# Block transpose of attention outputs via a DRAM scratch tile, with its step schedule and the MLP's first transpose

A Trainium2 kernel in Tile, reviewed for correctness before it was run.

## The reference

~~~python
import math
import jax
import jax.numpy as jnp
from jax import lax
import numpy as np
D_MODEL = 2048
BATCH = 1
SEQ = 256
DEPTH = 2
CHUNK = 128
EPS = 1e-6
D_FF = 4 * D_MODEL
N_RET_LAYERS = (DEPTH + 1) // 2
N_MLSTM_LAYERS = DEPTH // 2
RET_HEADS = D_MODEL // 256
RET_DK = D_MODEL // RET_HEADS
RET_QK = RET_HEADS * RET_DK
RET_V = 2 * D_MODEL
RET_DV = RET_V // RET_HEADS
RET_IN = 2 * RET_QK + 2 * RET_V
ROPE_BASE = 10000.0
ML_HEADS = 8
ML_QK = D_MODEL // 2
ML_DQK = ML_QK // ML_HEADS
ML_V = D_MODEL
ML_DV = ML_V // ML_HEADS
ML_IN = 2 * ML_QK + 2 * ML_V + 2 * ML_HEADS
GATE_SOFTCAP = 15.0
kernel_name = "hybrid_retention_mlstm_sqrelu_sandwich"
def rms_norm(x, g):
    xf = x.astype(jnp.float32)
    y = xf * lax.rsqrt(jnp.mean(xf * xf, axis=-1, keepdims=True) + EPS)
    return (y * g.astype(jnp.float32)).astype(x.dtype)
def rotary(t, cos, sin):
    t1, t2 = jnp.split(t, 2, axis=-1)
    return jnp.concatenate([t1 * cos - t2 * sin, t2 * cos + t1 * sin], axis=-1)
def to_chunks(t):
    b, s, h, d = t.shape
    return t.reshape(b, s // CHUNK, CHUNK, h, d).transpose(1, 0, 3, 2, 4)
def gate_chunks(t):
    b, s, h = t.shape
    return t.reshape(b, s // CHUNK, CHUNK, h).transpose(1, 0, 3, 2)
def from_chunks(t):
    nc, b, h, c, d = t.shape
    return t.transpose(1, 0, 3, 2, 4).reshape(b, nc * c, h, d)
def retention(h, w_in, w_out, cos, sin):
    b, s, _ = h.shape
    proj = h @ w_in
    q, k, v, g = jnp.split(proj, [RET_QK, 2 * RET_QK, 2 * RET_QK + RET_V], axis=-1)
    q = rotary(q.reshape(b, s, RET_HEADS, RET_DK).astype(jnp.float32), cos, sin)
    k = rotary(k.reshape(b, s, RET_HEADS, RET_DK).astype(jnp.float32), cos, sin) * (RET_DK ** -0.5)
    v = v.reshape(b, s, RET_HEADS, RET_DV).astype(jnp.float32)
    log_gamma = jnp.log1p(-jnp.power(2.0, -5.0 - jnp.arange(RET_HEADS, dtype=jnp.float32)))
    idx = jnp.arange(CHUNK, dtype=jnp.float32)
    rel = idx[:, None] - idx[None, :]
    decay = jnp.where(rel >= 0, jnp.exp(jnp.maximum(rel, 0.0) * log_gamma[:, None, None]), 0.0)
    xi = jnp.exp((idx + 1.0) * log_gamma[:, None])[..., None]
    zeta = jnp.exp((CHUNK - 1.0 - idx) * log_gamma[:, None])[..., None]
    g_chunk = jnp.exp(CHUNK * log_gamma)[:, None, None]
    def step(state, xs):
        qc, kc, vc = xs
        scores = jnp.einsum('bhnd,bhmd->bhnm', qc, kc) * decay
        inner = jnp.einsum('bhnm,bhme->bhne', scores, vc)
        cross = jnp.einsum('bhnd,bhde->bhne', qc, state) * xi
        new_state = state * g_chunk + jnp.einsum('bhmd,bhme->bhde', kc * zeta, vc)
        return new_state, inner + cross
    state0 = jnp.zeros((b, RET_HEADS, RET_DK, RET_DV), jnp.float32)
    _, y = lax.scan(step, state0, (to_chunks(q), to_chunks(k), to_chunks(v)))
    y = from_chunks(y)
    mu = jnp.mean(y, axis=-1, keepdims=True)
    var = jnp.mean(jnp.square(y - mu), axis=-1, keepdims=True)
    y = ((y - mu) * lax.rsqrt(var + EPS)).reshape(b, s, RET_V).astype(h.dtype)
    return (jax.nn.silu(g) * y) @ w_out
def mlstm(h, w_in, b_gate, norm_g, w_out):
    b, s, _ = h.shape
    proj = h @ w_in
    q, k, v, o, gates = jnp.split(
        proj, [ML_QK, 2 * ML_QK, 2 * ML_QK + ML_V, 2 * ML_QK + 2 * ML_V], axis=-1)
    gates = gates.astype(jnp.float32) + b_gate.astype(jnp.float32)
    gates = GATE_SOFTCAP * jnp.tanh(gates / GATE_SOFTCAP)
    i_log = gates[..., :ML_HEADS]
    f_log = jax.nn.log_sigmoid(gates[..., ML_HEADS:])
    q = q.reshape(b, s, ML_HEADS, ML_DQK).astype(jnp.float32)
    k = k.reshape(b, s, ML_HEADS, ML_DQK).astype(jnp.float32) * (ML_DQK ** -0.5)
    v = v.reshape(b, s, ML_HEADS, ML_DV).astype(jnp.float32)
    causal = jnp.tril(jnp.ones((CHUNK, CHUNK), dtype=bool))
    def step(carry, xs):
        c_st, n_st, m_st = carry
        qc, kc, vc, ic, fc = xs
        bcum = jnp.cumsum(fc, axis=-1)
        d_log = bcum[..., :, None] - bcum[..., None, :] + ic[..., None, :]
        d_log = jnp.where(causal, d_log, -jnp.inf)
        inter_log = bcum + m_st[..., None]
        m_out = jnp.maximum(inter_log, jnp.max(d_log, axis=-1))
        d_w = jnp.exp(d_log - m_out[..., None])
        inter_w = jnp.exp(inter_log - m_out)
        scores = jnp.einsum('bhnd,bhsd->bhns', qc, kc) * d_w
        num = jnp.einsum('bhns,bhse->bhne', scores, vc) \
            + inter_w[..., None] * jnp.einsum('bhnd,bhde->bhne', qc, c_st)
        den = jnp.sum(scores, axis=-1) + inter_w * jnp.einsum('bhnd,bhd->bhn', qc, n_st)
        h_out = num / jnp.maximum(jnp.abs(den), jnp.exp(-m_out))[..., None]
        b_tot = bcum[..., -1]
        w_log = b_tot[..., None] - bcum + ic
        m_new = jnp.maximum(b_tot + m_st, jnp.max(w_log, axis=-1))
        w_s = jnp.exp(w_log - m_new[..., None])
        carry_decay = jnp.exp(b_tot + m_st - m_new)
        kw = kc * w_s[..., None]
        c_new = carry_decay[..., None, None] * c_st + jnp.einsum('bhsd,bhse->bhde', kw, vc)
        n_new = carry_decay[..., None] * n_st + jnp.sum(kw, axis=2)
        return (c_new, n_new, m_new), h_out
    carry0 = (jnp.zeros((b, ML_HEADS, ML_DQK, ML_DV), jnp.float32),
              jnp.zeros((b, ML_HEADS, ML_DQK), jnp.float32),
              jnp.zeros((b, ML_HEADS), jnp.float32))
    _, y = lax.scan(step, carry0, (to_chunks(q), to_chunks(k), to_chunks(v),
                                   gate_chunks(i_log), gate_chunks(f_log)))
    y = from_chunks(y)
    y = y * lax.rsqrt(jnp.mean(y * y, axis=-1, keepdims=True) + EPS)
    y = (y.reshape(b, s, ML_V) * norm_g.astype(jnp.float32)).astype(h.dtype)
    return (y * jax.nn.sigmoid(o)) @ w_out
def sqrelu_mlp(h, w1, w2):
    return jnp.square(jax.nn.relu(h @ w1)) @ w2
def setup_inputs(seed: int = 0) -> dict:
    key = jax.random.key(seed)
    ks = jax.random.split(key, 12)
    f32 = jnp.float32
    x = jax.random.normal(ks[0], (BATCH, SEQ, D_MODEL), f32)
    positions = jnp.broadcast_to(jnp.arange(SEQ, dtype=jnp.int32), (BATCH, SEQ))
    norm_g = 1.0 + 0.05 * jax.random.normal(ks[1], (DEPTH, 4, D_MODEL), f32)
    ret_w_in = jax.random.normal(ks[2], (N_RET_LAYERS, D_MODEL, RET_IN), f32) * D_MODEL ** -0.5
    ret_w_out = jax.random.normal(ks[3], (N_RET_LAYERS, RET_V, D_MODEL), f32) * RET_V ** -0.5
    mlstm_w_in = jax.random.normal(ks[4], (N_MLSTM_LAYERS, D_MODEL, ML_IN), f32) * D_MODEL ** -0.5
    i_bias = 0.1 * jax.random.normal(ks[5], (N_MLSTM_LAYERS, ML_HEADS), f32)
    f_bias = jnp.linspace(3.0, 6.0, ML_HEADS, dtype=f32)[None, :] \
        + 0.1 * jax.random.normal(ks[6], (N_MLSTM_LAYERS, ML_HEADS), f32)
    mlstm_b_gate = jnp.concatenate([i_bias, f_bias], axis=-1)
    mlstm_norm_g = 1.0 + 0.05 * jax.random.normal(ks[7], (N_MLSTM_LAYERS, ML_V), f32)
    mlstm_w_out = jax.random.normal(ks[8], (N_MLSTM_LAYERS, ML_V, D_MODEL), f32) * ML_V ** -0.5
    mlp_w1 = jax.random.normal(ks[9], (DEPTH, D_MODEL, D_FF), f32) * D_MODEL ** -0.5
    mlp_w2 = jax.random.normal(ks[10], (DEPTH, D_FF, D_MODEL), f32) * D_FF ** -0.5
    return {"x": x, "positions": positions, "norm_g": norm_g,
            "ret_w_in": ret_w_in, "ret_w_out": ret_w_out,
            "mlstm_w_in": mlstm_w_in, "mlstm_b_gate": mlstm_b_gate,
            "mlstm_norm_g": mlstm_norm_g, "mlstm_w_out": mlstm_w_out,
            "mlp_w1": mlp_w1, "mlp_w2": mlp_w2}
def reference(x, positions, norm_g, ret_w_in, ret_w_out, mlstm_w_in, mlstm_b_gate,
              mlstm_norm_g, mlstm_w_out, mlp_w1, mlp_w2):
    inv_freq = jnp.power(ROPE_BASE, -jnp.linspace(0.0, 1.0, RET_DK // 2, dtype=jnp.float32))
    ang = positions.astype(jnp.float32)[..., None, None] * inv_freq
    cos, sin = jnp.cos(ang), jnp.sin(ang)
    for i in range(DEPTH):
        g = norm_g[i]
        h = rms_norm(x, g[0])
        if i % 2 == 0:
            j = i // 2
            y = retention(h, ret_w_in[j], ret_w_out[j], cos, sin)
        else:
            j = i // 2
            y = mlstm(h, mlstm_w_in[j], mlstm_b_gate[j], mlstm_norm_g[j], mlstm_w_out[j])
        x = x + rms_norm(y, g[1])
        y = sqrelu_mlp(rms_norm(x, g[2]), mlp_w1[i], mlp_w2[i])
        x = x + rms_norm(y, g[3])
    return x
_drawn_inputs = setup_inputs
def setup_inputs(seed=0):
    import zlib
    import numpy as np
    out = dict(_drawn_inputs(seed))
    spreads = {}
    factors = {}
    for name, (base, spread) in spreads.items():
        noise = np.random.default_rng([zlib.crc32(name.encode()), seed]).standard_normal(out[name].shape)
        drawn = base * np.exp(spread * noise) if base else spread * noise
        out[name] = jnp.asarray(drawn.astype(out[name].dtype))
    for name, factor in factors.items():
        out[name] = (out[name] * factor).astype(out[name].dtype)
    return out
~~~

## The kernel before

This version deadlocked:

~~~text
DeadlockException: Deadlock detected!
Tile zq_6695 (needed by I-6696, InstDMACopy from kernel.py::401) is waiting for a slot of tag 'z' of pool 'work' (bufs=2); all of that tag's slots are held by zb_6669, zb_6671.
If the tiles on a line above must be live at the same time, raise bufs= for their tag or give some of them another tag.
  line 983, in kernel: with tile.TileContext(nc) as tc:
~~~

Parts that the change does not touch are left out, as marked.

~~~python
from contextlib import ExitStack
import numpy as np
import concourse.bass as bass
import concourse.tile as tile
from concourse import mybir
from concourse.masks import make_identity
from concourse._compat import with_exitstack
F32 = mybir.dt.float32
F32R = mybir.dt.float32r
BF16 = mybir.dt.bfloat16
I32 = mybir.dt.int32
AF = mybir.ActivationFunctionType
ALU = mybir.AluOpType
AX = mybir.AxisListType
PSUM = bass.MemoryType.PSUM
P = 128
D = 2048
KT = D // P
S = 256
EPS = 1e-6
MAGIC = 12582912.0
TWO_PI = float(np.float32(2.0 * np.pi))
HALF = float(np.float32(0.49999997))
KA = 2
KB = 2 * KA
UN = 4 // KA
CE = KA * 512
KG = 4 * KA
SPLIT = 9
RAW = 4
# ... lines 31 to 34 left out
NV = 11
NG = 3
PACE = 1.5
X0 = 9
XN = 1
WARM = 14
EARLY = 4
RH, RV = 8, 4096
MV, MG = 2048, 6144
# ... lines 44 to 52 left out
def trunk(ctx, tc, x, xt, positions, gcols, grows, w_rqk, w_rvg, w_ro, w_mqk, w_mvo, w_mg, b_gate,
          mg_cols, w_mo, w1a, w1b, w2, inv_freq, decay, out):
    nc = tc.nc
    const = ctx.enter_context(tc.tile_pool(name="const", bufs=1))
    wp = ctx.enter_context(tc.tile_pool(name="wp", bufs=SPLIT))
    work = ctx.enter_context(tc.tile_pool(name="work", bufs=1))
    small = ctx.enter_context(tc.tile_pool(name="small", bufs=3))
    dram = ctx.enter_context(tc.tile_pool(name="dram", bufs=1, space=bass.MemoryType.DRAM))
    psA = ctx.enter_context(tc.tile_pool(name="psA", bufs=4, space=PSUM))
    psB = ctx.enter_context(tc.tile_pool(name="psB", bufs=4, space=PSUM))
    gc_0 = const.tile([P, KT], F32, name="gc_0")
    nc.scalar.dma_start(out=gc_0, in_=gcols[:, 0:KT])
    gc_sb = const.tile([P, 2, 4, KT], F32, name="gc_sb")
    nc.gpsimd.dma_start(out=gc_sb.rearrange("p a b k -> p (a b k)"), in_=gcols)
    ident = const.tile([P, P], F32, name="ident")
    make_identity(nc, ident)
    neg_half = const.tile([P, 4], F32, name="neg_half")
    nc.gpsimd.memset(neg_half, -0.5)
    ones = const.tile([P, 2, 2, 2], F32, name="ones")
    nc.gpsimd.memset(ones, 1.0)
    x_sb = const.tile([P, 2, D], F32, name="x_sb")
    yacc = const.tile([P, 2, D], F32, name="yacc")
    hT_room = const.tile([P, 128 + KT * 2 * S], F32R, name="hT")
    hT = hT_room[:, 72:72 + KT * 2 * S].rearrange("p (k s) -> p k s", s=2 * S)
    rs = const.tile([P, 2, 2], F32, name="rs")
    rrow = const.tile([P, S], F32, name="rrow")
    xt_sb = [work.tile([P, KT // 2, S], F32, tag="zT", name="xt_sb", bufs=2) for _ in range(2)]
    def load_xt(k0, k1, queue):
        queue.dma_start(out=xt_sb[k0 // 8][:, k0 % 8:(k1 - 1) % 8 + 1, :], in_=xt[:, k0:k1, :])
    def load_x(t, nb):
        sl = slice(nb * 512, (nb + 1) * 512)
        nc.sync.dma_start(out=x_sb[:, t, sl], in_=x[t * P:(t + 1) * P, sl])
    mg_sb = const.tile([P, KT], F32, name="mg_sb")
    nc.gpsimd.dma_start(out=mg_sb, in_=mg_cols)
    bg_sb = const.tile([8, 2], F32, name="bg_sb")
# ... lines 88 to 97 left out
    due = []
    def later(delay, fn):
        due.append((now[0] + delay, fn))
    def load_w(w):
        return lambda raw, queue: queue.dma_start(out=raw, in_=w)
    def mm_a(ps, xt, kt0, t, w, first, last, cols=slice(0, 512)):
        wh = w[0].rearrange("p (t c) -> p t c", c=512)
        wl = w[1].rearrange("p (t c) -> p t c", c=512)
        for i in range(KA):
            xh = xt[:, kt0 + i, t * P:(t + 1) * P]
            xl = xt[:, kt0 + i, S + t * P:S + (t + 1) * P]
            nc.tensor.matmul(ps, xh, wh[:, i, cols], start=first and i == 0, stop=False)
            nc.tensor.matmul(ps, xh, wl[:, i, cols], start=False, stop=False)
            nc.tensor.matmul(ps, xl, wh[:, i, cols], start=False, stop=last and i == KA - 1)
    def upper_b(ps, xt, kt0, wh, first, last):
        wh = wh.rearrange("p (t c) -> p t c", c=256)
        for i in range(KB):
            for j in range(2):
                nc.tensor.matmul(ps[j], wh[:, i, j * P:(j + 1) * P], xt[:, kt0 + i, :],
                                 start=first and i == 0, stop=last and i == KB - 1)
    def lower_b(ps, xt, kt0, wl):
        wl = wl.rearrange("p (t c) -> p t c", c=256)
# ... lines 120 to 126 left out
    def acc_tile():
        return psA.tile([P, 512], F32, tag="acc", name="acc")
# ... lines 129 to 186 left out
    def block_b(w, evac, between={}):
# ... lines 188 to 190 left out
        turns = (((0, 0),), ((0, 1), (1, 0)), ((1, 1), (1, 2), (1, 3)), ((0, 2), (0, 3)))
        for k, turn in enumerate(turns):
            used = sorted({c for _, c in turn})
            def go(ws, k=k, turn=turn, used=used):
                if not box:
                    box.extend([acc_tile(), acc_tile()])
                for low, c in turn:
                    w = ws[used.index(c)][low]
                    if low:
# ... lines 200 to 205 left out
            if k in between:
                step(lambda ws, f=between[k]: f())
    def out_slice(w, zt, first, between={}):
        for nb in range(4):
            box = {}
            for c in range(UN):
                i = chunk(load_w(w[nb, c]))
                def go(ws, nb=nb, c=c, box=box):
# ... lines 214 to 220 left out
                    for t in range(2):
                        dst = yacc[:, t, nb * 512:(nb + 1) * 512]
                        if first:
                            nc.scalar.copy(dst, box[t])
                        else:
# ... lines 226 to 229 left out
    def out_last(w, zt, layer, which, gcol, final):
        ids = [[chunk(load_w(w[nb, c])) for c in range(UN)] for nb in range(4)]
        state = {"ps": {}, "ss": {}}
        def finish(t, i, lo, hi):
            last = hi == D
            if last:
                pre = small.tile([P, 1], F32, tag="v", name="pre")
# ... lines 237 to 241 left out
            ss = state["ss"][t][:, i:i + 1]
            if not last:
                later(1, lambda: (square_sum(y, ss),
                                  nc.gpsimd.tensor_tensor(y, y, g, op=ALU.mult)))
            else:
                square_sum(y, ss)
                m = small.tile([P, 1], F32, tag="m", name="m")
                nc.vector.scalar_tensor_tensor(m, ss, 1.0 / D, pre, op0=ALU.mult, op1=ALU.add)
                r = small.tile([P, 1], F32, tag="r", name="r")
# ... lines 251 to 253 left out
        def piece(ts, i, lo, hi):
            nb, cols = lo // 512, slice(lo % 512, (hi - 1) % 512 + 1)
            for c in range(UN):
                def go(ws, c=c):
                    z = zt()
                    if lo == 0 and c == 0:
                        if 0 in ts:
                            load_rows(state, layer, which)
                        for t in ts:
                            state["ss"][t] = small.tile([P, 5], F32, tag="ss", name="ss")
                    for t in ts:
                        if c == 0:
                            state["ps"][t] = acc_tile()
                        mm_a(state["ps"][t][:, 0:hi - lo], z, KA * c, t, ws[0], c == 0, c == UN - 1, cols)
                    if c == UN - 1:
                        for t in ts:
# ... lines 270 to 278 left out
    def load_rows(state, layer, which):
        rows = []
        for i, tag in enumerate(("vh", "vb")):
            r = work.tile([P, 1032 if tag == "vh" else 1024], F32, tag=tag, name="rows")
# ... lines 283 to 290 left out
    def weigh(ps, w, j):
        pt = work.tile([P, 384], F32, tag="rs", name="pt")
        nc.vector.tensor_tensor(pt, ps, w, op=ALU.mult)
        h = work.tile([P, 384], F32R, tag="s%d" % j, name="pth")
        l = work.tile([P, 384], F32R, tag="s%d" % (2 + j), name="ptl")
        nc.scalar.copy(h, pt)
        nc.vector.tensor_tensor(l, pt, h.bitcast(F32), op=ALU.subtract)
        return h, l
    def mm_pv(ps, pt, sl, vh, vl, first, last):
        nc.tensor.matmul(ps, pt[0][:, sl], vh, start=first, stop=False)
        nc.tensor.matmul(ps, pt[0][:, sl], vl, start=False, stop=False)
        nc.tensor.matmul(ps, pt[1][:, sl], vh, start=False, stop=last)
    def warm_up():
        a = small.tile([P, 1], F32, tag="v", name="warm")
        nc.vector.memset(a, 0.0)
        nc.scalar.mul(a, a, 1.0)
        b = work.tile([P, 512], BF16, tag="rc", name="idle")
        nc.vector.memset(b, 0.0)
        ps = psA.tile([P, 512], F32, tag="acc", name="idle_ps")
        for _ in range(WARM):
            nc.tensor.matmul(ps, b[:, 0:P], b, start=True, stop=True)
    def square_sum(src, acc):
        junk = work.tile([P, 512], BF16, tag="rc", name="junk")
        nc.scalar.activation(junk[:, 0:src.shape[-1]], src, AF.Square, accum_out=acc)
    def rstd_many(ss, n, k):
        m = small.tile([P, k], F32, tag="mm", name="mm")
        nc.vector.tensor_scalar(m, ss, 1.0 / n, EPS, op0=ALU.mult, op1=ALU.add)
        r = small.tile([P, k], F32, tag="rm", name="rm")
        nc.gpsimd.tensor_tensor(r, m, neg_half[:, 0:k], op=ALU.pow)
        return r
    def rstd_of(ss, n, parts=4, out=None):
        v = small.tile([P, 1], F32, tag="v", name="v")
        if parts > 1:
            nc.vector.tensor_reduce(v, ss, axis=AX.X, op=ALU.add)
            ss = v
        m = small.tile([P, 1], F32, tag="m", name="m")
        nc.vector.tensor_scalar(m, ss, 1.0 / n, EPS, op0=ALU.mult, op1=ALU.add)
        if out is None:
            out = small.tile([P, 1], F32, tag="r", name="r")
        nc.gpsimd.tensor_tensor(out, m, neg_half[:, 0:1], op=ALU.pow)
        return out
    def residual(t, r, gcol, final):
        def add(nb):
            sl = slice(nb * 512, (nb + 1) * 512)
            if final and t and nb == 0:
                nc.scalar.mul(yacc[:, t, sl], yacc[:, t, sl], r)
                nc.gpsimd.tensor_tensor(x_sb[:, t, sl], yacc[:, t, sl], x_sb[:, t, sl], op=ALU.add)
            else:
                nc.vector.scalar_tensor_tensor(x_sb[:, t, sl], yacc[:, t, sl], r, x_sb[:, t, sl],
                                               op0=ALU.mult, op1=ALU.add)
        for nb in range(4):
            if final:
                add(nb)
            else:
                later(nb + t, lambda nb=nb: add(nb))
        if final:
            for i, nb in enumerate((1, 2, 3, 0)):
                sl = slice(nb * 512, (nb + 1) * 512)
                (nc.scalar if i % 2 else nc.sync).dma_start(out=out[t * P:(t + 1) * P, sl], in_=x_sb[:, t, sl])
        if not final:
            pre_norm(t, gcol, D1 if t else D0)
            if t == 0:
                held.update(range(now[0], now[0] + 5))
                slow.update(range(now[0] + 5, now[0] + 15))
    def pre_norm(t, gcol, delays):
        for nb in range(4):
            later(delays[nb], lambda nb=nb: turn_x(t, nb, gcol))
        later(delays[4], lambda: norm(t))
    def turn_x(t, nb, gcol):
        transpose_split(x_sb[:, t, nb * 512:(nb + 1) * 512], hT, 4 * nb, t, gcol)
    def norm(t):
        ss = small.tile([P, 4], F32, tag="ss2", name="ss2")
        for nb in range(4):
            later(nb, lambda nb=nb: square_sum(x_sb[:, t, nb * 512:(nb + 1) * 512], ss[:, nb:nb + 1]))
        def finish():
            rstd_of(ss, D, out=rs[:, t, 0:1])
            nc.gpsimd.tensor_scalar(rs[:, t, 1:2], rs[:, t, 0:1], 0.5, None, op0=ALU.mult)
        later(5, finish)
    def row_scale():
        ps = psB.tile([P, S], F32, tag="b", name="rr")
        for t in range(2):
            nc.tensor.matmul(ps[:, t * P:(t + 1) * P], rs[:, t, 0:1].broadcast_to([P, P]), ident,
                             start=True, stop=True)
        nc.scalar.copy(rrow, ps)
    def transpose_split(src, dst, kt0, t, gcol=None):
        ps = psB.tile([P, 4, P], F32, tag="b", name="tr")
        for i in range(4):
            nc.tensor.transpose(ps[:, i, :], src[:, i * P:(i + 1) * P], ident)
        hs = slice(t * P, (t + 1) * P)
        ls = slice(S + t * P, S + (t + 1) * P)
        if gcol is None:
            h = dst[:, kt0:kt0 + 4, hs]
            nc.scalar.copy(h, ps)
            nc.vector.tensor_tensor(dst[:, kt0:kt0 + 4, ls], ps, h.bitcast(F32), op=ALU.subtract)
        else:
            for i in range(4):
                nc.scalar.mul(dst[:, kt0 + i, hs], ps[:, i, :], gcol[:, kt0 + i:kt0 + i + 1])
            for i in range(4):
                h = dst[:, kt0 + i, hs]
                g = gcol[:, kt0 + i:kt0 + i + 1]
                nc.vector.scalar_tensor_tensor(dst[:, kt0 + i, ls], ps[:, i, :], g, h.bitcast(F32),
                                               op0=ALU.mult, op1=ALU.subtract)
    def turn_blocks(src, dst, kt0, t, gcol=None):
        b = work.tile([P, 512], F32, tag="z", name="zb", bufs=2)
        nc.vector.transpose(b.rearrange("p (m k c) -> p k m c", m=4, c=32),
                            src.rearrange("p (k m c) -> p k m c", m=4, c=32))
        def place():
            q = work.tile([P, 512], F32, tag="z", name="zq", bufs=2)
            for i in range(4):
                cols = slice(P * i, P * i + P)
                nc.sync.dma_start(out=q[:, cols].rearrange("(m a) f -> a m f", a=32),
                                  in_=b[32 * i:32 * i + 32].rearrange("a (m f) -> a m f", m=4))
            later(2, lambda: parts(q.rearrange("p (i k c) -> p k i c", k=4, c=32)))
        def parts(q):
            def part(k, lo):
                return dst[:, k, lo + t * P:lo + t * P + P].rearrange("p (i c) -> p i c", c=32)
            for i in range(4):
                if gcol is None:
                    nc.scalar.copy(part(kt0 + i, 0), q[:, i])
                else:
                    nc.scalar.mul(part(kt0 + i, 0), q[:, i], gcol[:, i:i + 1])
            for i in range(4):
                h = part(kt0 + i, 0).bitcast(F32)
                if gcol is None:
                    nc.vector.tensor_tensor(part(kt0 + i, S), q[:, i], h, op=ALU.subtract)
                else:
                    nc.vector.scalar_tensor_tensor(part(kt0 + i, S), q[:, i], gcol[:, i:i + 1], h,
                                                   op0=ALU.mult, op1=ALU.subtract)
        later(1, place)
    def z_tile():
        return work.tile([P, 4, 2 * S], F32R, tag="zT", name="zT", bufs=2)
    cos = const.tile([P, S], F32, name="cos")
    sin = const.tile([P, S], F32, name="sin")
    inv = small.tile([P, 1], F32, tag="inv", name="inv", bufs=1)
    nc.gpsimd.dma_start(out=inv, in_=inv_freq)
    pos_i = work.tile([P, S], I32, tag="z", name="pos_i", bufs=2)
    nc.gpsimd.dma_start(out=pos_i, in_=positions.partition_broadcast(P))
    def make_rotary():
        def tmp(nm):
            tag = {"ang": "s0", "al": "s2", "acc": "s3", "rnd": "q", "frac": "rs"}[nm]
            return work.tile([P, S], F32, tag=tag, name=nm)
        ang = tmp("ang")
        nc.vector.tensor_copy(ang, pos_i)
        nc.vector.tensor_scalar(ang, ang, inv, None, op0=ALU.mult)
        ahr = work.tile([P, S], F32R, tag="s1", name="ahr")
        nc.vector.tensor_copy(ahr, ang)
        ah = ahr.bitcast(F32)
        al = tmp("al")
        nc.vector.tensor_tensor(al, ang, ah, op=ALU.subtract)
        p = inv_two_pi_parts(5)
        acc = tmp("acc")
        rnd = tmp("rnd")
        nc.vector.tensor_scalar(acc, ah, p[4], None, op0=ALU.mult)
        for src, c in ((al, p[3]), (ah, p[3]), (al, p[2])):
            nc.vector.scalar_tensor_tensor(acc, src, c, acc, op0=ALU.mult, op1=ALU.add)
        frac = tmp("frac")
        def fold(src, c):
            nc.vector.tensor_scalar(rnd, src, c, MAGIC, op0=ALU.mult, op1=ALU.add)
            nc.vector.tensor_scalar(rnd, rnd, MAGIC, None, op0=ALU.subtract)
            nc.vector.scalar_tensor_tensor(frac, src, c, rnd, op0=ALU.mult, op1=ALU.subtract)
            nc.vector.tensor_tensor(acc, acc, frac, op=ALU.add)
        def angle(dst, shift):
            if shift:
                nc.vector.tensor_scalar(acc, acc, shift, None, op0=ALU.add)
            nc.vector.tensor_scalar(rnd, acc, MAGIC, None, op0=ALU.add)
            nc.vector.tensor_scalar(rnd, rnd, MAGIC, None, op0=ALU.subtract)
            nc.vector.tensor_tensor(frac, acc, rnd, op=ALU.subtract)
            nc.vector.tensor_scalar(frac, frac, HALF, -HALF, op0=ALU.min, op1=ALU.max)
            nc.scalar.activation(dst, frac, AF.Sin, scale=TWO_PI)
        for n, (src, c) in enumerate(((ah, p[2]), (al, p[1]), (ah, p[1]), (al, p[0]), (ah, p[0]))):
            later(2 + n, lambda src=src, c=c: fold(src, c))
        later(8, lambda: angle(sin, 0.0))
        later(9, lambda: angle(cos, 0.25))
        later(10, scale_rotary)
    def scale_rotary():
        row_scale()
        nc.vector.tensor_tensor(cos, cos, rrow, op=ALU.mult)
        nc.vector.tensor_tensor(sin, sin, rrow, op=ALU.mult)
    def spread(scores, values, turn, first, last):
        def go():
            values()
            later(4, lambda: turn(0))
            later(5 if last else 6, lambda: turn(1))
        return {0: scores, 2: go} if last else {2: scores, 5: go} if first else {1: scores, 3: go}
    def retention_phase(layer):
        live = [dict() for _ in range(RH)]
        def v_evac(h):
            def go(ps, t):
                if t == 0:
                    live[h]["vh"] = work.tile([P, 1032], F32R, tag="vh", name="vh")
                    live[h]["vl"] = work.tile([P, 1032], F32R, tag="vl", name="vl")
                sl = slice(t * 512, (t + 1) * 512)
                split_scaled(ps, rs[:, t, 0:1], live[h]["vh"][:, sl], live[h]["vl"][:, sl])
            return go
        def g_evac(h):
            def go(ps, t):
                if t == 0:
                    live[h]["g"] = work.tile([P, 1024], F32, tag="vb", name="g")
                nc.scalar.activation(live[h]["g"][:, t * 512:(t + 1) * 512], ps, AF.Silu,
                                     scale=rs[:, t, 0:1])
            return go
        def qk_evac(h, nm, scale):
            def go(ps):
                a = work.tile([P, 2, S], F32, tag="rc", name="rc")
                b = work.tile([P, 2, S], F32, tag="rs", name="rs")
                r = work.tile([P, 2, S], F32, tag=nm, name=nm)
                for j in range(2):
                    halves(r[:, j], ps[j])
                    for dst, f in ((a, cos), (b, sin)):
                        if scale == 1.0:
                            nc.vector.tensor_tensor(dst[:, j], r[:, j], f, op=ALU.mult)
                        else:
                            nc.vector.scalar_tensor_tensor(dst[:, j], r[:, j], scale, f,
                                                           op0=ALU.mult, op1=ALU.mult)
                nc.gpsimd.tensor_tensor(r[:, 0, :], a[:, 0, :], b[:, 1, :], op=ALU.subtract)
                nc.gpsimd.tensor_tensor(r[:, 1, :], a[:, 1, :], b[:, 0, :], op=ALU.add)
                live[h][nm] = r
                if nm == "q":
                    dc = work.tile([P, 384], F32, tag="w", name="dc", bufs=2)
                    nc.gpsimd.dma_start(out=dc, in_=decay[h])
                    live[h]["dc"] = dc
            return go
        def attn(h, last=False):
            L = live[h]
            def scores():
                ps = psB.tile([P, 384], F32, tag="b", name="sc")
                for m, n0, n1, c0 in ((0, 0, 256, 0), (1, 128, 256, 256)):
                    for d in range(2):
                        nc.tensor.matmul(ps[:, c0:c0 + n1 - n0], L["k"][:, d, m * P:(m + 1) * P],
                                         L["q"][:, d, n0:n1], start=d == 0, stop=d == 1)
                L["pt"] = weigh(ps, L["dc"], h % 2)
            def values():
                mv = small.tile([P, 2, 2], F32, tag="mv", name="mv")
                pv = []
                for t in range(2):
                    ps = psB.tile([P, 512], F32, tag="b", name="pv")
                    pairs = ((0, 0),) if t == 0 else ((128, 0), (256, 1))
                    for i, (c, m) in enumerate(pairs):
                        sl = slice(m * 512, (m + 1) * 512)
                        mm_pv(ps, L["pt"], slice(c, c + P), L["vh"][:, sl], L["vl"][:, sl],
                              i == 0, i == len(pairs) - 1)
                    pv.append(ps)
                for t in range(2):
                    st = small.tile([P, 6], F32, tag="st", name="st")
                    nc.vector.bn_stats(st, pv[t])
                    nc.vector.bn_aggr(mv[:, t, :], st)
                r = rstd_many(mv[:, :, 1], 1.0, 2)
                def scale():
                    L["z"] = []
                    for t in range(2):
                        z = work.tile([P, 512], F32, tag="z", name="z", bufs=2)
                        nc.vector.tensor_scalar(z, pv[t], mv[:, t, 0:1], r[:, t:t + 1],
                                                op0=ALU.subtract, op1=ALU.mult)
                        g = L["g"][:, t * 512:(t + 1) * 512]
                        nc.vector.tensor_tensor(g, z, g, op=ALU.mult)
                        L["z"].append(g)
                later(1, scale)
            def turn(t):
                if t == 0:
                    L["zT"] = z_tile()
                (transpose_split if last else turn_blocks)(L["z"][t], L["zT"], 0, t)
            return spread(scores, values, turn, h == 0, last)
        def in_v(h):
            block_a(w_rvg[h], v_evac(h))
# ... lines 555 to 560 left out
        def start(c):
# ... lines 562 to 572 left out
            if c == 0:
                later(N0, lambda: norm(0))
                later(N1, lambda: norm(1))
        block_a(w_rvg[0], lambda ps, t: later(NV, lambda: v_evac0(ps, t)), before=start,
                tile=lambda: psB.tile([P, 512], F32, tag="b", name="acc0"))
        step(lambda ws: make_rotary())
        block_a(w_rvg[RH], lambda ps, t: later(NG, lambda: g_evac0(ps, t)))
        in_qk(0)
        for h in range(1, RH):
# ... lines 582 to 589 left out
    def mlstm_phase(layer):
        G = 4
# ... lines 592 to 611 left out
        def gate_math(ps):
            tags = {"e": "s0", "u": "s1", "d": "s2", "ln": "s3", "ig": "rc", "fg": "rs", "M": "s1",
                    "bc": "s2", "a": "s0", "mo": "s3", "ab": "rs"}
            def t8(nm):
                return work.tile([P, S], F32, tag=tags[nm], name=nm)[0:8]
            one8 = work.tile([P, P], F32, tag="z", name="one8", bufs=2)[0:8]
            nc.gpsimd.memset(one8, 1.0)
            b15 = small.tile([8, 2], F32, tag="b15", name="b15", bufs=1)
            nc.vector.tensor_scalar(b15, bg_sb, 1.0 / 15.0, None, op0=ALU.mult)
            ig, fg = t8("ig"), t8("fg")
            raw = work.tile([P, S], F32, tag="s0", name="graw")
            low = work.tile([P, S], F32, tag="s1", name="glow")
# ... lines 624 to 644 left out
            for c in range(2):
                sl = slice(c * P, (c + 1) * P)
                nc.vector.tensor_tensor_scan(bc[:, sl], one8, fg[:, sl], 0.0, op0=ALU.mult, op1=ALU.add)
            nc.vector.tensor_tensor(a, ig, bc, op=ALU.subtract)
# ... lines 649 to 651 left out
            mn = small.tile([8, 1], F32, tag="mn", name="mn", bufs=1)
# ... lines 653 to 656 left out
            Md = dram.tile([8, S], F32, name="Md")
            nc.gpsimd.dma_start(out=Md, in_=M)
            gt.update(a=a, ab=ab, Md=Md, mo=mo)
        def gate_cols():
            ps = psB.tile([P, 5, 8], F32, tag="b", name="gc")
# ... lines 662 to 664 left out
            ac = const.tile([P, 3, 8], F32, name="ac")
            en = const.tile([P, 2, 8], F32, name="en")
# ... lines 667 to 670 left out
        def v_evac(g):
            def go(ps, t):
                if t == 0:
                    for nm, one in (("vh", 1.0), ("vl", 0.0)):
                        v = work.tile([P, 1032], F32R, tag=nm, name=nm)
# ... lines 676 to 681 left out
        def o_evac(g):
            def go(ps, t):
                if t == 0:
                    live[g]["o"] = work.tile([P, 1024], F32, tag="vb", name="o")
# ... lines 686 to 689 left out
        def qk_evac(g, nm, scale):
            def go(ps):
                r = work.tile([P, 2, S], F32, tag=nm, name=nm)
# ... lines 693 to 701 left out
        def attn(g):
            L = live[g]
            def load_m():
                L["w"] = []
                for j in range(2):
                    h = 2 * g + j
                    w = work.tile([P, 384], F32, tag="w", name="w", bufs=2)
# ... lines 709 to 723 left out
            def scores():
                weights()
                L["pt"] = []
                for j in range(2):
                    ps = psB.tile([P, 384], F32, tag="b", name="sc")
# ... lines 729 to 732 left out
            def values():
                pv = []
                for t in range(2):
                    for j in range(2):
                        ps = psB.tile([P, 512], F32, tag="b", name="pv")
                        pairs = ((0, 0),) if t == 0 else ((128, 0), (256, 1))
                        for i, (c, m) in enumerate(pairs):
                            mm_pv(ps[:, 0:258], L["pt"][j], slice(c, c + P), L["vh"][:, m, j, :],
                                  L["vl"][:, m, j, :], i == 0, i == len(pairs) - 1)
                        pv.append(ps)
                d = small.tile([P, 4], F32, tag="d", name="d")
                for i, ps in enumerate(pv):
                    t, h = i // 2, 2 * g + i % 2
                    di = d[:, i:i + 1]
                    nc.vector.tensor_scalar(di, ps[:, 256:257], -1.0, gt["en"][:, t, h:h + 1],
                                            op0=ALU.mult, op1=ALU.max)
                    nc.vector.tensor_tensor(di, ps[:, 256:257], di, op=ALU.max)
                nc.vector.reciprocal(d, d)
                ss = small.tile([P, 4], F32, tag="ssh", name="ssh")
                for i, ps in enumerate(pv):
                    junk = work.tile([P, 512], BF16, tag="rc", name="junk")
                    nc.scalar.activation(junk[:, 0:256], ps[:, 0:256], AF.Square, scale=d[:, i:i + 1],
                                         accum_out=ss[:, i:i + 1])
                def scale():
                    r = rstd_many(ss, 256.0, 4)
                    nc.gpsimd.tensor_tensor(r, r, d, op=ALU.mult)
                    def finish():
                        L["z"] = []
                        for t in range(2):
                            for j in range(2):
                                i = 2 * t + j
                                o = L["o"][:, t * 512 + j * 256:t * 512 + (j + 1) * 256]
                                nc.vector.scalar_tensor_tensor(o, pv[i][:, 0:256], r[:, i:i + 1], o,
                                                               op0=ALU.mult, op1=ALU.mult)
                            L["z"].append(L["o"][:, t * 512:(t + 1) * 512])
                    later(1, finish)
                later(1, scale)
            def turn(t):
                if t == 0:
                    L["zT"] = z_tile()
                (transpose_split if g == G - 1 else turn_blocks)(L["z"][t], L["zT"], 0, t,
                                                                 mg_sb[:, 4 * g:4 * g + 4])
            def values_next():
                values()
                if g + 1 < G:
                    live[g + 1]["load_m"]()
            L["load_m"] = load_m
            return spread(scores, values_next, turn, g == 0, g == G - 1)
        def in_v(g, skew=False):
            block_a(w_mvo[g], v_evac(g), skew)
        def in_o(g):
            block_a(w_mvo[4 + g], o_evac(g))
        def in_qk(g, between={}):
            block_b(w_mqk[g], qk_evac(g, "q", None), between)
            block_b(w_mqk[4 + g], qk_evac(g, "k", float(np.float32(128.0 ** -0.5))),
                    {k - 4: f for k, f in between.items()})
        parts = [attn(g) for g in range(G)]
        in_v(0, skew=True)
        gates()
        in_o(0)
        step(lambda ws: gate_cols())
        in_qk(0)
        for g in range(1, G):
            in_qk(g, parts[g - 1])
            in_v(g)
            in_o(g)
            if g < G - 1:
                out_slice(w_mo[g - 1], lambda g=g: live[g - 1]["zT"], g == 1)
        out_slice(w_mo[G - 2], lambda: live[G - 2]["zT"], False, parts[G - 1])
        out_last(w_mo[G - 1], lambda: live[G - 1]["zT"], layer, 1,
                 gc_sb[:, layer, 2, :], False)
    def mlp_phase(layer, final):
        NS = 16
        a, b = w1b[layer], w2[layer]
        mids = [None] * NS
        first = {}
        def evac_rows(ps, t):
            r = work.tile([P, 512], F32, tag="qk"[t], name="r")
            nc.scalar.activation(r, ps, AF.Relu, scale=rs[:, t, 0:1])
            nc.vector.tensor_tensor(r, r, r, op=ALU.mult)
            first[t] = r
        def turn():
            mids[0] = z_tile()
            for t in range(2):
                turn_blocks(first[t], mids[0], 0, t)
        def evac_cols(s, half):
            def go(ps):
                if half == 0:
                    mids[s] = z_tile()
                r = work.tile([P, 2, S], F32, tag="rc", name="r")
                for j in range(2):
                    halves(r[:, j], ps[j])
                    nc.vector.scalar_tensor_tensor(r[:, j], r[:, j], 0.0, rrow, op0=ALU.max, op1=ALU.mult)
                r2 = work.tile([P, 2, S], F32, tag="rs", name="r2")
                nc.gpsimd.tensor_tensor(r2, r, r, op=ALU.mult)
                h = mids[s][:, 2 * half:2 * half + 2, 0:S]
                nc.scalar.square(h, r)
                nc.vector.tensor_tensor(mids[s][:, 2 * half:2 * half + 2, S:2 * S], r2, h.bitcast(F32),
                                        op=ALU.subtract)
            return go
        def in_slice(s, between={}):
            for half in range(2):
                block_b(a[2 * (s - 1) + half], evac_cols(s, half),
                        {k - 4 * half: f for k, f in between.items()})
        block_a(w1a[layer], evac_rows, skew=True)
        in_slice(1, {1: row_scale, 3: turn})
        for s in range(2, NS):
            out_slice(b[s - 2], lambda s=s: mids[s - 2], s == 2)
            in_slice(s)
        out_slice(b[NS - 2], lambda: mids[NS - 2], False)
        nxt = None if final else gc_sb[:, layer + 1, 0, :]
        out_last(b[NS - 1], lambda: mids[NS - 1], layer, 3, nxt, final)
    retention_phase(0)
    mlp_phase(0, False)
    mlstm_phase(1)
    mlp_phase(1, True)
    def pace(n):
        return n // 2 + (n > 0) if n < 16 else int(8 + (n - 15) * PACE)
    last_use = {}
    for n, (ids, _) in enumerate(steps):
        for i in ids:
            last_use[i] = n
    tiles = {}
    gone = split = 0
    loaded = [0]
    def load_to(end, queue=nc.sync):
        for i in range(loaded[0], min(end, len(loads))):
            before = {1: (2, 4), 2: (4, 6), 3: (6, 8), 4: (8, 12), 6: (12, 16)}
            if i in before and i < 4:
                load_xt(*before[i], nc.sync if i == 1 else queue)
            for k in range(XN * (i - X0), XN * (i - X0 + 1)):
                if 0 <= k < 8:
                    load_x(k // 4, k % 4)
            tiles[i] = wp.tile([P, CE], F32, tag="raw", name="raw", bufs=RAW)
            if i == 0:
                nc.sync.dma_start(out=tiles[i][:, 0:512], in_=w_rvg[0, 0, :, 0:512])
                load_xt(0, 2, nc.scalar)
                nc.sync.dma_start(out=tiles[i][:, 512:CE], in_=w_rvg[0, 0, :, 512:CE])
            else:
                loads[i](tiles[i], queue)
            if i in before and i >= 4:
                load_xt(*before[i], queue)
            loaded[0] = i + 1
    ctx.enter_context(tc.manual_schedule())
    load_to(1)
    warm_up()
    load_to(2, nc.scalar)
    for n, (ids, fn) in enumerate(steps):
        now[0] = n
        while gone < len(loads) and last_use[gone] < n:
            gone += 1
        soon = max([i for ids_, _ in steps[n:n + 3] for i in ids_], default=-1)
        many = 0 if n in held else 1 if n in slow else SPLIT
        def split_next(now):
            nonlocal split
            if split:
                load_to(split + RAW)
            raw = tiles[split]
            wh = wp.tile([P, CE], F32R, tag="wh", name="wh")
            for part in (slice(0, 512), slice(512, CE)) if split < EARLY else (slice(0, CE),):
                nc.scalar.copy(wh[:, part], raw[:, part])
                if split == 0:
                    load_to(loaded[0] + 1, nc.scalar)
            packed = split in packed_ids
            wl = wh if packed else wp.tile([P, CE], F32R, tag="wl", name="wl")
# ... lines 898 to 902 left out
            def low(early=split < EARLY):
                h = wh.bitcast(F32)
                for part in (slice(0, 512), slice(512, CE)) if early else (slice(0, CE),):
                    nc.vector.tensor_tensor(wl[:, part], raw[:, part], h[:, part], op=ALU.subtract)
            if packed:
# ... lines 908 to 910 left out
            else:
                later(0, low)
            split += 1
        def split_to(end, now):
# ... lines 915 to 950 left out
def kernel(**inputs):
# ... lines 952 to 979 left out
    args = [nc.dram_tensor(k, v.shape, mybir.dt.from_np(v.dtype), kind="ExternalInput").ap()
            for k, v in arrays.items()]
    out = nc.dram_tensor("out", (S, D), F32, kind="ExternalOutput").ap()
# ... lines 983 to 987 left out
~~~

## The change

The attention output of each head but the last of a phase is turned into feature-major layout without the tensor engine: VectorE transposes 32x32 blocks, and DMAs then move the blocks to their partitions. The blocks now go through a DRAM scratch tile, so that every SBUF side of a DMA keeps its partitions in the leading dimension. The second half of a head starts four steps after the first, so that the two-slot tag `z` covers both chains. The MLP's first slice, which needs both halves at once, uses the tensor-engine transpose and keeps its rows in tag `z`.

~~~diff
--- before.py
+++ after.py
@@ -393,14 +393,16 @@
     def turn_blocks(src, dst, kt0, t, gcol=None):
         b = work.tile([P, 512], F32, tag="z", name="zb", bufs=2)
         nc.vector.transpose(b.rearrange("p (m k c) -> p k m c", m=4, c=32),
                             src.rearrange("p (k m c) -> p k m c", m=4, c=32))
-        def place():
+        def away():
+            d = dram.tile([P, 512], F32, tag="zd", name="zd", bufs=2)
+            nc.sync.dma_start(out=d, in_=b)
+            later(2, lambda: back(d.rearrange("(i a) (m f) -> m a i f", i=4, m=4)))
+        def back(d):
             q = work.tile([P, 512], F32, tag="z", name="zq", bufs=2)
-            for i in range(4):
-                cols = slice(P * i, P * i + P)
-                nc.sync.dma_start(out=q[:, cols].rearrange("(m a) f -> a m f", a=32),
-                                  in_=b[32 * i:32 * i + 32].rearrange("a (m f) -> a m f", m=4))
+            for m in range(4):
+                nc.sync.dma_start(out=q[32 * m:32 * m + 32].rearrange("a (i f) -> a i f", i=4), in_=d[m])
             later(2, lambda: parts(q.rearrange("p (i k c) -> p k i c", k=4, c=32)))
         def parts(q):
             def part(k, lo):
                 return dst[:, k, lo + t * P:lo + t * P + P].rearrange("p (i c) -> p i c", c=32)
@@ -415,9 +417,9 @@
                     nc.vector.tensor_tensor(part(kt0 + i, S), q[:, i], h, op=ALU.subtract)
                 else:
                     nc.vector.scalar_tensor_tensor(part(kt0 + i, S), q[:, i], gcol[:, i:i + 1], h,
                                                    op0=ALU.mult, op1=ALU.subtract)
-        later(1, place)
+        later(1, away)
     def z_tile():
         return work.tile([P, 4, 2 * S], F32R, tag="zT", name="zT", bufs=2)
     cos = const.tile([P, S], F32, name="cos")
     sin = const.tile([P, S], F32, name="sin")
@@ -469,9 +471,9 @@
     def spread(scores, values, turn, first, last):
         def go():
             values()
             later(4, lambda: turn(0))
-            later(5 if last else 6, lambda: turn(1))
+            later(5 if last else 8, lambda: turn(1))
         return {0: scores, 2: go} if last else {2: scores, 5: go} if first else {1: scores, 3: go}
     def retention_phase(layer):
         live = [dict() for _ in range(RH)]
         def v_evac(h):
@@ -806,16 +808,16 @@
         a, b = w1b[layer], w2[layer]
         mids = [None] * NS
         first = {}
         def evac_rows(ps, t):
-            r = work.tile([P, 512], F32, tag="qk"[t], name="r")
+            r = work.tile([P, 512], F32, tag="z", name="r", bufs=2)
             nc.scalar.activation(r, ps, AF.Relu, scale=rs[:, t, 0:1])
             nc.vector.tensor_tensor(r, r, r, op=ALU.mult)
             first[t] = r
         def turn():
             mids[0] = z_tile()
             for t in range(2):
-                turn_blocks(first[t], mids[0], 0, t)
+                transpose_split(first[t], mids[0], 0, t)
         def evac_cols(s, half):
             def go(ps):
                 if half == 0:
                     mids[s] = z_tile()
~~~

## The check

The check is the build for the chip, then a run in the instruction-level simulator with its race detector on. The run must end, and the outputs must be finite and agree with the reference within bounds. The ways it can end:

A. it passes
B. a data race: two accesses to the same memory (SBUF, PSUM or DRAM) that nothing orders, a PSUM bank conflict among them
C. a semaphore race: a wait that different increments can meet, or an increment or clear that is not ordered with a wait and can change what the wait sees
D. deadlock or hang: instructions wait on each other for ever, whether the build finds the cycle, the simulator stops, or the run times out
E. NaN or inf turns up in an output or on the way
F. wrong values: finite, but they differ from the reference by more than the check allows
G. a read of memory that was never written or still holds another tile's data, or an access out of bounds
H. the build refuses the kernel: no space, an operand or instruction that the hardware rules do not allow, or a check of the builder such as low-precision accumulation
I. the chip stops the program with an error

## The review, before the run

**Layout.** After `nc.vector.transpose`, `b[32i+c, 128m+32k+a] = src[32i+a, 128k+32m+c]`, because both views run in the order k, m, c with 32-wide blocks. The scratch tile `d` is a plain copy of `b`. The view `"(i a) (m f) -> m a i f"` gives `d[m][a,i,f] = b[32i+a, 128m+f]`. The load puts this at `q[32m+a, 128i+f]`, so `q[32m+c, 128i+32k+a]` holds feature 128k+32m+c of token 32i+a. `parts` reads `"p (i k c) -> p k i c"` and writes columns `(i c)` of k-tile k, which is the layout that `transpose_split` produces. The gain `gcol[:, i:i+1]` is right because every caller passes kt0=0.

**DMA shapes.** The old `"(m a) f -> a m f"` stepped partitions in a later dimension of an SBUF operand. The Trainium skill's DMA page says that this builds but mis-addresses. Now `q[32*m:32*m+32]` keeps partitions first, and only the DRAM side is permuted. Both sides are [32, 4, 128] with 512-byte runs.

**Ordering through DRAM.** `d` is a pool tile, so Tile orders the store and the four loads. `Md` already takes this path. The store covers all of `d`, and the four loads cover all of `q`.

**Slots of `z` (2).** Let turn(0) run at step n.
- zb0 lives n..n+1 and zq0 lives n+3..n+5.
- turn(1) is now at n+4, so zb1 lives n+4..n+5 and zq1 lives n+7..n+9.
- The peak is two, zq0 with zb1, and neither needs a third slot to finish.
- With the old spacing of 2, the longer chain would have been tighter.
- The retention `scale` tiles fall at v+1, before turn(0) at v+4. The chain ends at v+13, well before the next head's values.
- `pos_i` and `one8` are used outside these windows.

**MLP.** The reported deadlock had two `zb` tiles allocated back to back, which matches `turn()` calling `turn_blocks` for both t. That call is gone. The two `r` tiles fill `z`, and `transpose_split` reads them without needing another `z` slot. The last attention head uses `transpose_split`, so no chain is pending when the MLP starts. The F32 source, F32 identity and F32R destination are a combination already in use.

**Slots of `zd` (2).** **Tiles of `zd` (bufs=2).** d0 lives n+1..n+3 and d1 lives n+5..n+7. This is safe.

**Consumer of zT.** The last `parts` call is at v+13, and the first `out_slice` matmul must be emitted after it.
- A middle head has 4 steps of the k block after `go`, then two `block_a` calls.
- With 16 k-tiles in chunks of KA=2, each call should be 8 steps, so `out_slice` begins near v+21.
- For head 0, `go` comes after the k block's second turn, which gives about v+19.
- The body of `block_a` is left out. At four steps per call, head 0 would fail.

**Source lifetime.** The `vb` tile holding g or o is read until v+8. The next head's evacuation into `vb` comes at the end of the second `block_a`, near v+18 or later. This is safe.

**Queues.** `away` and `back` share the sync queue with the weight loads. They wait only on work emitted earlier, so they can stall the queue but cannot close a cycle.

**Numerics.** The path only moves fp32 data. The split into `h` and `q - h` is unchanged.

**Least trusted place.** The fp32 `nc.vector.transpose` with a three-dimensional free pattern deserves the least trust. It passed tracing in the earlier version, but that version never reached the simulator. The v+13 margin against the unseen step count comes second.

Chances: A 0.72, B 0.04, C 0.01, D 0.08, E 0.01, F 0.05, G 0.04, H 0.04, I 0.01

Forecast: A

## The result

The version passed the check.

## Why

The earlier version stopped in the build with a `zq` tile waiting while `zb_6669` and `zb_6671` held both slots of tag `z`. That message decides where the cycle was.

**Where the cycle was.** In each attention head of the earlier version but the last of a phase, which uses `transpose_split`, `turn(0)` fell four steps after `go` and `turn(1)` six. `place` followed each by one step. The code order of tag `z` was therefore `zb`, `zq`, `zb`, `zq`, and two `zb` tiles never stood together.

Among the printed callers, they stand together only in the MLP's `turn()`, which called `turn_blocks(first[t], mids[0], 0, t)` for both values of t. There the code order is `zb`, `zb`, and then the first `zq` from `place`. The waiter comes after both holders. It needs a slot, and the first `zb` is freed only by the DMAs that write that `zq`.

**Why the new version has no such cycle.** The MLP edit takes the reported cycle out, and the scratch tile takes the same wait out of the helper.
- The MLP now calls `transpose_split(first[t], mids[0], 0, t)`, which takes no `z` tile. Its `r` tiles may fill both slots, because they are read straight into PSUM.
- In the heads, `nc.sync.dma_start(out=d, in_=b)` frees `zb` without needing another `z` slot.

One slip would have brought a deadlock back on the same tag: keeping `turn_blocks` in `turn()` while `r` moved to tag `z`. Both slots would hold `r`, the next `zb` would wait, and `r` would be freed only by the transpose that writes `zb` (not run).

**Slots in the heads.** Let v be the step of `go`.
- `zb` is written at v+4 and `zq` at v+7, with `parts` at v+9.
- The second chain runs at v+8, v+11 and v+13.
- Counted in steps of the schedule, at most two `z` tiles and one `zd` tile are in use at a time.

**Indices.** The blocks satisfy `b[32i+c, 128m+32k+a] = src[32i+a, 128k+32m+c]`. The view `"(i a) (m f) -> m a i f"` loads them so that `q[32m+c, 128i+32k+a]` holds feature 128k+32m+c of token 32i+a. `parts` reads exactly that through `"p (i k c) -> p k i c"`. Exchanging i and m in the DRAM view would still fit every shape, because both are four, and would give finite wrong values (not run).

**Ordering through DRAM.** `d` is a pool tile, so Tile orders the store before the four loads. The store writes all of `d`, and the loads fill all of `q`. Whether Tile would order a DRAM scratch made outside its pools is not shown.

**Reader of `zT`.** In the mLSTM loop, `out_slice` of the previous head comes after two `block_a` calls; the matching lines of the retention loop are left out. Its matmuls must be emitted after `parts` at v+13. If they were emitted earlier, they would read parts of `zT` that had not been written (not run). The pass shows that the order held.

**What the evidence does not settle.** No run leaves out one edit alone, so the need for the new spacing of 8 is not shown. By the slot count, the DRAM chain would also fit at the old spacing. The earlier DMA form never ran, so whether its values were wrong in the simulator is unknown. The exact margin in steps rests on lines left out.

## On a chip

The simulator pass does not show the time of the extra trip through DRAM, nor whether the waits on the sync queue delay the weight loads that share it; nothing shown measures either. The partition-first form of the new SBUF operands follows the rule on the Trainium skill's DMA page, so the addressing fault described there for the chip does not apply to these DMAs. How the fp32 block transpose with its three-dimensional pattern behaves on silicon is not shown.

## The review in hindsight

The forecast was right. The step that decided it was tying the two `zb` holders to the MLP's `turn()`, then seeing that "`transpose_split` reads them without needing another `z` slot". The index algebra closed the main danger of wrong values.

The slot argument has a small weakness. "With the old spacing of 2, the longer chain would have been tighter" is loose. At that spacing `zb` is written at v+4 and v+6 and `zq` at v+7 and v+9. The first `zb` is freed by its store at v+5, so two slots still suffice. The stronger argument, which the review gives only as "neither needs a third slot to finish", is that a `zb` no longer needs a `zq` in order to be released. It rests on the line `nc.sync.dma_start(out=d, in_=b)` and does not depend on the spacing between the two halves.

The review also said that the deadlock "matches" the MLP call. The code order allowed a firmer statement: in the heads a `zq` always stood between the two `zb` tiles, so no other printed call could leave two `zb` tiles holding the tag.

The doubt about the step count of `block_a` was fair, since its body is left out.

## What to carry to other kernels

When a tile is released only by an instruction that writes another tile of the same tag, write out the first writes of that tag in code order for every caller. A helper that fits when its calls are staggered can deadlock when one caller runs it twice in a row. Moving an intermediate to a different tag or memory can break the hold-and-wait, but check what other tiles are moved into the freed tag at the same time. When DMAs regroup partitions, keep the partition dimension leading on the SBUF side, put the permutation on the DRAM side, and prove the layout by index algebra.
